# A change to a kernel

A Trainium2 kernel in raw Bass. Each change is traced through the code before it is run; then its result is given, and at the end why.

## The inputs

From the reference program:

~~~python
D_MODEL = 1024
BATCH = 1
SEQ = 256
DEPTH = 2
N_CONV_LAYERS = DEPTH // 2
N_MLA_LAYERS = DEPTH - N_CONV_LAYERS
CONV_WIDTH = 3
V_HEAD_DIM = 128
N_HEADS = D_MODEL // V_HEAD_DIM
QK_NOPE_DIM = 128
QK_ROPE_DIM = 64
KV_LORA_RANK = D_MODEL // 4
Q_LORA_RANK = 3 * D_MODEL // 8
D_FF = -(-8 * D_MODEL // (3 * 256)) * 256
ROPE_THETA = 10000.0
RMS_EPS = 1e-6
Q_BLOCK = 128
DEPTH_2 = 1
EPS = 1e-6
GRID_W = 64
D_MIX = D_MODEL
GLA_HEADS = 4
GLA_DK = 64
GLA_DV = 128
GLA_KEY_WIDTH = GLA_HEADS * GLA_DK
GLA_WIDTH = GLA_HEADS * GLA_DV
GLA_GATE_RANK = 16
GLA_GATE_NORM = 16.0
GLA_CHUNK = 64
ATT_HEADS = 8
ATT_KV_HEADS = 2
ATT_HEAD_DIM = 64
ATT_WIDTH = ATT_HEADS * ATT_HEAD_DIM
ATT_KV_WIDTH = ATT_KV_HEADS * ATT_HEAD_DIM
N_GROUPS = 8
EXPERTS_PER_GROUP = 8
N_EXPERTS = N_GROUPS * EXPERTS_PER_GROUP
TOP_K = 2
D_EXPERT = 512
MOE_BLOCK = 128
D_IN = 2336
_drawn_inputs = setup_inputs
def setup_inputs(seed=0):
    out = dict(first_inputs(seed))
    for name, value in second_inputs(seed + 1).items():
        if name != "x":
            out[name + "_2"] = value
    return out
def setup_inputs(seed=0):
    import zlib
    import numpy as np
    out = dict(_drawn_inputs(seed))
    spreads = {}
    factors = {'conv_ffn_norm_g': 3.571,
     'kv_norm_g': 6.471,
     'kv_latent_norm_g': 5.748,
     'mla_norm_g': 8.0,
     'mla_q_norm_g': 8.0,
     'mla_ffn_norm_g': 3.34,
     'gla_up_fwd_bias_2': 3.766,
     'gla_up_bwd_bias_2': 4.036,
     'gla_out_gain_2': 4.461,
     'q_norm_gain_2': 3.543,
     'k_norm_gain_2': 4.444,
     'att_out_gain_2': 4.831,
     'norm2_gain_2': 2.947,
     'b_group_2': 8.0,
     'b_expert_2': 7.219,
     'final_gain_2': 2.826}
    for name, (base, spread) in spreads.items():
        noise = np.random.default_rng([zlib.crc32(name.encode()), seed]).standard_normal(out[name].shape)
        drawn = base * np.exp(spread * noise) if base else spread * noise
        out[name] = __import__('jax').numpy.asarray(drawn.astype(out[name].dtype))
    for name, factor in factors.items():
        out[name] = (out[name] * factor).astype(out[name].dtype)
    return out
~~~

## The kernel

This version passes the check below. Parts that the changes do not touch are left out, as marked.

~~~python
import concourse.bass as bass
from concourse import mybir
import numpy as np
F32 = mybir.dt.float32
F32R = mybir.dt.float32r
I32 = mybir.dt.int32
U32 = mybir.dt.uint32
ALU = mybir.AluOpType
ACT = mybir.ActivationFunctionType
AX = mybir.AxisListType.X
P = 128
T = 256
TT = T // P
D = 1024
KD = D // P
EPS = 1e-6
# ... lines 17 to 19 left out
HEADS = 8
NOPE = 128
ROPE = 64
VD = 128
QR = 384
# ... lines 25 to 27 left out
AH, AKV, AD = 8, 2, 64
NG, EPG = 8, 8
NE = NG * EPG
DE = 512
CAP = 32
QUAD = P // CAP
BIG_NEG = -3.0e38
# ... lines 35 to 48 left out
U_WIN = U_FFN2 + N_FFN
N_WIN = 10
U_WOUT = U_WIN + N_WIN
U_MOE = U_WOUT + 4
# ... lines 53 to 70 left out
def shape_constants():
    c = np.zeros((P, NCONST), np.float32)
    def put(name, a):
        at, n = CONST[name]
# ... lines 75 to 87 left out
    for tt in range(TT):
        t = tt * P + p
        row, col = (t // 64).astype(np.float32), (t % 64).astype(np.float32)
        ang = np.concatenate([row[:, None] * inv, col[:, None] * inv], axis=1).astype(np.float32)
        at = CONST["ax_cos"][0] + 32 * tt
        c[:, at:at + 32] = np.cos(ang)
        at = CONST["ax_sin"][0] + 32 * tt
# ... lines 95 to 99 left out
def program(nc, a, consts_d, out):
    sems, chained = {}, {}
    def s(name):
        name = chained.get(name, name)
        if name not in sems:
            sems[name] = nc.alloc_semaphore(name)
        return sems[name]
    stages = {}
    for kind, runs in (
            ("acc", [(t, 2) for t in ("cv", "ffn1", "mla", "ffn2", "mix")]),
# ... lines 110 to 120 stand in the diff
                    ("mo", 2)]),
            ("h", [("cv", 3), ("ffn1", 3), ("mla", 3), ("ffn2", 3), ("mix", 3)])):
        base = 0
        for tag, n in runs:
            stages[f"{tag}_{kind}"] = (f"all_{kind}", base)
            base += n
    for sem, runs in (
            ("win_pe", [("logits", 1), ("aqT", 1), ("akT", 1), ("gscores", 1), ("kl_T", 1), ("kv", 1), ("own", 1), ("past", 1)]),
# ... lines 129 to 134 left out
    def mark(name, n):
        sem, base = stages.get(name, (name, 0))
        return s(sem), base + n
# ... lines 138 to 156 left out
    at = nc.lookup_mloc(x_slots).addr
# ... lines 158 to 161 left out
    small = sb("small", [P, 256])
    WORK = 14336
    work = sb("work", [P, WORK])
    ps = nc.alloc_psum_tensor("ps", [P, 8, 512], F32)
# ... lines 166 to 168 left out
    def const(name):
        at, n = CONST[name]
        return cst[:, at:at + n]
    ident = const("ident")
    def col(name, i=0):
        return pcol[:, ROWS[name] + i:ROWS[name] + i + 1]
    def wk(at, n):
        assert at + n <= WORK
        return work[:, at:at + n]
    def bank(b, n=512, at=0):
        return ps[:, b, at:at + n]
    def num(u, i=None):
        return u if i is None else i * RAW + u
    def load(sp, u, unit, i=None):
        src, n = unit
        if u >= RAW:
            sp.wait_ge(s("raw_read"), num(u - RAW + 1, i))
        sp.dma_start(raw[:, u % RAW, 0:n], src).then_inc(s(f"raw_full{u % RAW}"), 16)
    def load_pair(sp, q, unit):
        if q < 2:
            sp.wait_ge(s("raw_read"), U_WIN + (6, 8)[q])
        else:
            sp.wait_ge(s("used"), U_WIN + 6 + q)
        sp.dma_start(ring[:, pair_at(q) + 1, :], unit[0]).then_inc(s(f"raw_full{(U_WOUT + q) % RAW}"), 16)
    def pair_hi(act, q):
        u = U_WOUT + q
        act.wait_ge(s(f"raw_full{u % RAW}"), 16 * (u // RAW + 1))
        act.activation(w_pair[:, pair_at(q), :], ring[:, pair_at(q) + 1, :], ACT.Copy).then_inc(s("hi_done"), 1)
    def pair_lo(dve, q):
        dve.wait_ge(s("hi_done"), U_WOUT + q + 1)
        dve.tensor_tensor(w_pair[:, pair_at(q) + 1, :], ring[:, pair_at(q) + 1, :], w_pair[:, pair_at(q), :].bitcast(F32), ALU.subtract)\
            .then_inc(s("raw_read"), 1)
    def split_hi(act, u, n, i=None):
        rev = u // RAW + 1
        act.wait_ge(s(f"raw_full{u % RAW}"), 16 * rev if i is None else i * 16 + 16 * rev)
        if u >= SPLIT:
            act.wait_ge(s("used"), num(u - SPLIT + 1, i))
        act.activation(w_split[:, u % SPLIT, 0, 0:n], raw[:, u % RAW, 0:n], ACT.Copy).then_inc(s("hi_done"), 1)
    def split_lo(dve, u, n, i=None):
        dve.wait_ge(s("hi_done"), num(u + 1, i))
        dve.tensor_tensor(w_split[:, u % SPLIT, 1, 0:n], raw[:, u % RAW, 0:n],
                          w_split[:, u % SPLIT, 0, 0:n].bitcast(F32), ALU.subtract).then_inc(s("raw_read"), 1)
    def lo_half(dve, u, half):
        n = size[u] // 2
        at = slice(n * half, n * half + n)
        dve.wait_ge(s("hi_done"), u + 1)
        return dve.tensor_tensor(w_split[:, u % SPLIT, 1, at], raw[:, u % RAW, at], w_split[:, u % SPLIT, 0, at].bitcast(F32), ALU.subtract)
    def first_hi(act):
        half = UNIT // 2
        act.wait_ge(s("first_half"), 16)
        act.activation(w_split[:, 0, 0, 0:half], raw[:, 0, 0:half], ACT.Copy).then_inc(s("first_hi"), 1)
        act.wait_ge(s("raw_full0"), 16)
        act.activation(w_split[:, 0, 0, half:UNIT], raw[:, 0, half:UNIT], ACT.Copy).then_inc(s("hi_done"), 1)
    def first_lo(dve):
        half = UNIT // 2
# ... lines 224 to 241 left out
    def keep_busy(pe, n, b):
        for _ in range(n):
            pe.matmul(bank(b), zeros[:, :], zeros[:, None, :].broadcast_to([P, 4, P]), start=True, stop=True, skip_group_check=True)
    def by_channel(pe, u, out_bank, x, i=None, ready=None, halves=False):
# ... lines 246 to 258 left out
        last.then_inc(s("used"), 1)
# ... lines 260 to 262 left out
        for tt in tiles:
# ... lines 264 to 281 left out
        for tt in range(TT):
# ... lines 283 to 315 left out
    sel = sb("sel", [P, TT, P])
# ... lines 317 to 321 left out
    def dve_step(dve, ins):
        steps["dve"] += 1
        ins.then_inc(s("dve_steps"), 1)
        dve.wait_ge(s("dve_steps"), steps["dve"])
    XN = 0
    SQ = (2048, 8448)
    def square(act, tag, q, tt):
        name, value = mark(f"{tag}_ssq", q)
        if value:
            act.wait_ge(name, value)
        x = h[:, tt, :]
        act.activation(wk(SQ[tag == "n2"], D), x, ACT.Square, accum_out=small[:, tt:tt + 1]).then_inc(s("all_ssq"), 1)
    def norm_act(act, tag, after):
        for tt in range(TT):
            act.wait_ge(*after(tt))
            square(act, tag, tt, tt)
    def tile_rstd_pool(pool, tag, q, tt):
        pool.wait_ge(*mark(f"{tag}_mean", q + 1))
        pool.tensor_tensor(small[:, 4 + tt:5 + tt], small[:, 2 + tt:3 + tt], const("half")[:, 0:1], ALU.pow).then_inc(s("all_rstd"), 1)
    def norm_pool(pool, tag):
        for tt in range(TT):
            tile_rstd_pool(pool, tag, tt, tt)
    def tile_rstd_dve(dve, tag, q, tt):
        dve.wait_ge(*mark(f"{tag}_ssq", q + 1))
        dve.tensor_scalar(small[:, 2 + tt:3 + tt], small[:, tt:tt + 1], 1.0 / D, EPS, ALU.mult, ALU.add).then_inc(s("all_mean"), 1)
# ... lines 347 to 350 left out
        for tt in range(TT):
            tile_rstd_dve(dve, tag, tt, tt)
            normed_rows(dve, tt)
    def norm_pe(pe, tag):
        for tt in range(TT):
            pe.wait_ge(*mark(f"{tag}_xn", tt + 1))
            for k in range(KD):
                last = pe.transpose(bank(k // 2, P, (k % 2) * T + tt * P), wk(XN + tt * D + k * P, P), ident)
                if tt == TT - 1 and k % 2:
                    last.then_inc(s("all_T"), 1)
    def turn_rows(pe, prev, tag, tt, ks):
# ... lines 362 to 368 stand in the diff
    def other_rows(pe, prev, tag):
        for ks in (range(4), range(4, KD)):
            turn_rows(pe, prev, tag, 1, ks)
    def squares_act(act, prev, tag, tt):
        act.wait_ge(*mark(f"{prev}_h", (1, 3)[tt]))
        square(act, tag, tt, tt)
    def add_sums(dve, units_done, prev, split=None):
        for q in range(3):
            if split is not None and q % 2 == 0:
                last = lo_half(dve, split, q // 2)
                if q:
                    last.then_inc(s("raw_read"), 1)
            tt, at, n = ((0, 0, D), (1, 0, 512), (1, 512, 512))[q]
            if q < 2:
                dve.wait_ge(*mark(f"{prev}_acc", q + 1))
            else:
                dve.wait_ge(s("used"), units_done)
            src = ps[:, 4 + 2 * tt + at // 512:4 + 2 * tt + (at + n) // 512, :].rearrange("p b n -> p (b n)")
            dve.tensor_tensor(h[:, tt, at:at + n], h[:, tt, at:at + n], src, ALU.add).then_inc(s("all_h"), 1)
    def both_rstd_dve(dve, tag):
        dve.wait_ge(*mark(f"{tag}_ssq", 2))
        dve.tensor_scalar(small[:, 2:4], small[:, 0:2], 1.0 / D, EPS, ALU.mult, ALU.add).then_inc(s("all_mean"), 1)
        dve.wait_ge(*mark(f"{tag}_rstd", 1))
    def both_rstd_pool(pool, tag, at=4):
        pool.wait_ge(*mark(f"{tag}_mean", 1))
        pool.tensor_tensor(small[:, at:at + 2], small[:, 2:4], const("half")[:, 0:1].broadcast_to([P, 2]), ALU.pow).then_inc(s("all_rstd"), 1)
# ... lines 395 to 397 left out
        for tt in range(TT):
# ... lines 399 to 402 left out
        for tt in range(TT):
# ... lines 404 to 476 left out
    def conv_out(pe, j, u):
        pe.wait_ge(s("cv_alo"), j + 1)
        last = by_token(pe, u, ACC, (aT_hi[:, j % 2], aT_lo[:, j % 2]), [0, 1], 2, D, 512, False, j == JC - 1,
                        between=first_rows(pe, "cv", "ffn1") if j == JC - 1 else None)
        last.then_inc(s("used"), 1)
    def conv_act(act):
# ... lines 483 to 488 left out
        for j in range(JC):
            u = conv_first_unit(j)
            def a_hi():
                act.wait_ge(s("cv_y"), 2 * j + 2)
                if j >= 2:
                    act.wait_ge(s("used"), conv_out_unit(j - 2) + 1)
                act.activation(aT_hi[:, j % 2].rearrange("p f t -> p (f t)"), wk(CV + 2048, 512), ACT.Copy)\
                    .then_inc(s("cv_ahi"), 1)
            act.wait_ge(s("used"), u + 1)
            if j:
                act.wait_ge(s("cv_z"), j)
            act.activation(wk(CV, 512), bank(conv_bank(j, 0)), ACT.Copy).then_inc(s("cv_c"), 1)
# ... lines 501 to 513 left out
    def conv_dve(dve):
# ... lines 515 to 523 left out
        for j in range(JC):
# ... lines 525 to 528 left out
            def each(op):
                for f in range(2):
                    last = op(f)
                dve_step(dve, last)
# ... lines 533 to 539 left out
            dve.wait_ge(s("used"), u + 2)
# ... lines 541 to 548 left out
            dve.wait_ge(s("used"), u + 3)
# ... lines 550 to 554 left out
            if j == ROWS_AT:
# ... lines 556 to 559 left out
                dve.tensor_tensor(gain, gain, pcol[:, ROWS["final_norm"]:ROWS["final_norm"] + KD], ALU.mult).then_inc(s("norm1_gain"), 1)
# ... lines 561 to 570 left out
    def ffn_pe(pe, n, base):
        t = f"ffn{n}"
        prev, after = (("cv", "mla"), ("mla", "n1"))[n - 1]
# ... lines 574 to 582 left out
        def down(u, slot_j, jj, i=None, last_block=False):
# ... lines 584 to 586 left out
            last.then_inc(s("used"), 1)
# ... lines 588 to 593 left out
    def ffn_act(act, n, base, prev, gain):
# ... lines 595 to 602 left out
        def a_hi(slot_j, jj, used, i=None):
            act.wait_ge(s(f"{t}_a"), jj)
            if used is not None:
                act.wait_ge(s("used"), num(used, i))
# ... lines 607 to 620 left out
    def ffn_dve(dve, n, base, gain, prev):
# ... lines 622 to 631 left out
        def gate(u, parity, jj0, i=None):
            dve.wait_ge(s("used"), num(u + 1, i))
# ... lines 634 to 636 left out
        def gated(u, parity, jj, jj0, i=None):
            dve.wait_ge(s("used"), num(u + 2, i))
# ... lines 639 to 663 left out
    def rstd_dve(dve, tag, groups, at, n):
# ... lines 665 to 667 left out
        last.then_inc(s("all_mean"), 1)
# ... lines 669 to 688 left out
        for tt in range(TT):
# ... lines 690 to 695 left out
        for c, src in ((c1, ang), (c2, r), (c3, r)):
# ... lines 697 to 806 left out
        def out_unit(q, tiles=range(TT)):
            pe.wait_ge(s("at_lo"), 2 * q + 2)
            last = by_token(pe, u + 10 + q, ACC, xT, [2 * q, 2 * q + 1], 2, D, 512, q == 0, q == 3,
                            between=first_rows(pe, "mla", "ffn2") if q == 3 else None, tiles=tiles)
# ... lines 811 to 820 left out
        for tt in range(TT):
# ... lines 822 to 829 left out
        for half in range(2):
# ... lines 831 to 912 left out
        for half in range(2):
# ... lines 914 to 941 left out
        for tt in range(TT):
# ... lines 943 to 950 left out
        for tt in range(TT):
# ... lines 952 to 956 left out
        for tt in range(TT):
# ... lines 958 to 1027 left out
        dve.tensor_scalar(small[:, 2:4], small[:, 0:2], 1.0 / D, EPS, ALU.mult, ALU.add).then_inc(s("all_mean"), 1)
        for tt in range(TT):
# ... lines 1030 to 1034 left out
        dve.tensor_scalar(small[:, 22:24], small[:, 20:22], 1.0 / D, EPS, ALU.mult, ALU.add).then_inc(s("all_mean"), 1)
        for tt in range(TT):
# ... lines 1037 to 1045 left out
        for tt in range(TT):
# ... lines 1047 to 1051 left out
        pool.tensor_tensor(small[:, 24:26], small[:, 22:24], const("half")[:, 0:1].broadcast_to([P, 2]), ALU.pow).then_inc(s("all_rstd"), 1)
# ... lines 1053 to 1101 left out
        for tt in range(TT):
# ... lines 1103 to 1146 left out
        for tt in range(TT):
# ... lines 1148 to 1167 left out
        for tt in range(TT):
# ... lines 1169 to 1181 left out
        for tt in range(TT):
# ... lines 1183 to 1197 left out
        act_step(act, act.activation(blk(5), blk(3), ACT.Exp, scale=-1.0))
# ... lines 1199 to 1202 left out
        for tt in range(TT):
# ... lines 1204 to 1212 left out
        act.activation(blk(6), blk(2), ACT.Exp, scale=-1.0).then_inc(s("e"), 1)
# ... lines 1214 to 1217 left out
        for tt in range(TT):
# ... lines 1219 to 1225 left out
        for at, first, n in parts:
# ... lines 1227 to 1229 left out
        for at, first, n in parts:
# ... lines 1231 to 1233 left out
        dve.tensor_scalar(small[:, 170:190], small[:, 88:108], 1.0 / AD, EPS, ALU.mult, ALU.add).then_inc(s("all_mean"), 1)
# ... lines 1235 to 1256 left out
        for tt in range(TT):
# ... lines 1258 to 1262 left out
        for tt in range(TT):
# ... lines 1264 to 1266 left out
    def qk_scaled_pool(pool):
        pool.wait_ge(*mark("qkn_rstd", 1))
        groups = wk(QK, 1280).rearrange("p (g c) -> p g c", c=AD)
        pool.tensor_tensor(groups, groups, small[:, 190:210][:, :, None].broadcast_to([P, 20, AD]), ALU.mult).then_inc(s("qk"), 1)
    def win_dve(dve):
# ... lines 1272 to 1278 left out
        dve.wait_ge(s("rb"), rb_turns["n1"])
        dve.wait_ge(s("used"), u + 4)
        dve.tensor_tensor(work[0:16, ZT:ZT + 512].rearrange("p (z t) -> p z t", z=2), ps[0:16, 6, :].rearrange("p (z t) -> p z t", z=2),
                          rb[0:16, None, :].broadcast_to([16, 2, T]), ALU.mult).then_inc(s("zt"), 1)
# ... lines 1283 to 1288 left out
        dve.wait_ge(s("used"), u + 6)
# ... lines 1290 to 1294 left out
            dve.tensor_tensor_scan(chunks(5, 0)[:, g, :], const("ones")[:, 0:CH], chunks(2, 0)[:, g, :], 0.0, ALU.mult, ALU.add)
            last = dve.tensor_tensor_scan(chunks(4, 1)[:, g, :], const("ones")[:, 0:CH], chunks(2, 1)[:, g, :], 0.0, ALU.mult, ALU.add)
# ... lines 1297 to 1333 left out
    def gla_masked_dve(dve):
        dve.wait_ge(s("mask_room"), 1)
        dve.wait_ge(*mark("gscores", 1))
        for d in range(2):
            for half in range(2):
# ... lines 1339 to 1341 left out
                for par in range(2):
                    dst = work[rows, A[(3, 7)[d]]:A[(3, 7)[d]] + 1024].rearrange("p (g c) -> p g c", c=2 * P)[:, :, par * P + 64 * half:par * P + 64 * half + 64]
                    src = ps[rows, 6 + par, 256 * d:256 * d + 256].rearrange("p (g c) -> p g c", c=64)
# ... lines 1345 to 1369 left out
        for tt in range(TT):
# ... lines 1371 to 1381 left out
    def gqa_pe(pe):
# ... lines 1383 to 1389 left out
        def turned(v):
            if v:
                pe.wait_ge(s("apt_read"), v)
            for kk in range(TT):
                for tt in range(TT):
                    last = pe.transpose(bank(P_BANK, P, T * kk + P * tt), xw(PB2 + 512 * (v % 2) + T * tt + P * kk, P), ident)
            last.then_inc(s("aprobs_T"), 1)
# ... lines 1397 to 1405 left out
        def w_out(q):
            by_token(pe, U_WOUT + q, ACC, oT, [2 * q, 2 * q + 1], 2, D, 512, q == 0, q == 3,
                     between=first_rows(pe, "mix", "n2") if q == 3 else None).then_inc(s("used"), 1)
# ... lines 1409 to 1435 left out
        first_w_out(0).then_inc(s("used"), 1)
# ... lines 1437 to 1447 left out
    def gla_rstd_pool(pool):
        for tt in range(TT):
            pool.wait_ge(*mark("g_mean", tt + 1))
            pool.tensor_tensor(small[:, 80 + 4 * tt:84 + 4 * tt], small[:, 72 + 4 * tt:76 + 4 * tt],
                               const("half")[:, 0:1].broadcast_to([P, 4]), ALU.pow).then_inc(s("all_rstd"), 1)
    def gqa_act(act):
        for t in range(AH + 1):
            if t < AH:
# ... lines 1456 to 1459 left out
                for tt in range(TT):
                    last = act.activation(xw(PB2 + 512 * (t % 2) + T * tt, T), bank(t % 2, T, T * tt), ACT.Exp,
                                          bias=small[:, m + tt:m + tt + 1], scale=AD ** -0.5,
                                          accum_out=small[:, m + 2 + tt:m + 3 + tt])
                last.then_inc(s("aexps"), 1)
            if t == 4:
                act.wait_ge(*mark("past", 1))
                act.activation(blk(0), ps[:, 6:8, :].rearrange("p b n -> p (b n)"), ACT.Copy).then_inc(s("past_read"), 1)
            if t >= 1:
# ... lines 1469 to 1472 left out
                act.activation(xw(PT2 + 512 * (v % 2), 512), bank(P_BANK), ACT.Copy).then_inc(s("apt_read"), 1)
            if t == 1:
                act.wait_ge(*mark("kl_T", 1))
                act.activation(blk(6), ps[:, 4:6, :].rearrange("p b n -> p (b n)"), ACT.Copy).then_inc(s("klt"), 1)
            if t == 4:
                for tt in range(TT):
# ... lines 1479 to 1481 left out
                    last.then_inc(s("all_ssq"), 1)
# ... lines 1483 to 1486 left out
        for tt in range(TT):
            last = act.activation(wk(A[2] + 512 * tt, 512), xw(OA + 512 * tt, 512), ACT.Square, accum_out=small[:, 164 + tt:165 + tt])
        last.then_inc(s("all_ssq"), 1)
        pair_hi(act, 2)
        operand_act(act, "mo", "on_T", [(ON_BANK, 2), (ON_BANK + 1, 2)], lambda k: col("att_out", k), oT, first=4)
    def gqa_dve(dve):
# ... lines 1493 to 1502 left out
        def gla_mean(tt):
            dve.wait_ge(*mark("g_ssq", tt + 1))
            dve.tensor_scalar(small[:, 72 + 4 * tt:76 + 4 * tt], small[:, 64 + 4 * tt:68 + 4 * tt], 1.0 / DV, EPS, ALU.mult, ALU.add)\
                .then_inc(s("all_mean"), 1)
# ... lines 1507 to 1535 left out
        for tt in range(TT):
# ... lines 1537 to 1539 left out
        operand_dve(dve, "mo", [(ON_BANK, 2), (ON_BANK + 1, 2)], lambda k: col("att_out", k), oT, first=4)
    XT2, XSTAT = 5120, 4096
    LG, EL, EM = 7168, 7328, 7456
    ONE = 7584
    AA, GATE, RANK, TMP = 7840, 7968, 8096, 8240
    TSEL = 7168
    GU, SI, AT, YS, ST = 8448, 8704, 8832, 9088, 9600
    N2 = 248
# ... lines 1548 to 1643 stand in the diff
        dve.wait_ge(s("gsum"), 2)
        dve.wait_ge(s("vexp"), 2)
        dve_step(dve, dve.tensor_scalar(by_tile(32), by_tile(31), 1.0, None, ALU.add))
        dve.reciprocal(by_tile(33), by_tile(32))
        dve_step(dve, dve.reciprocal(by_tile(34), by_tile(9)))
        dve_step(dve, dve.tensor_tensor(by_tile(36), by_tile(33), by_tile(34), ALU.mult))
        dve_step(dve, dve.tensor_tensor(by_tile(37), by_tile(36), by_tile(31), ALU.mult))
        for tt in range(TT):
            last = dve.tensor_scalar(wk(GATE + NE * tt, NE), wk(ONE + 128 * tt, NE), by_tile(36)[:, tt, :], None, ALU.mult)
        dve_step(dve, last)
        for tt in range(TT):
# ... lines 1655 to 1661 stand in the diff
            last = dve.tensor_scalar(small[:, 131 + q:132 + q], small[:, 130:131], float(CAP * (q + 1)), None, ALU.is_gt)
        dve_step(dve, last)
        dve_step(dve, dve.tensor_reduce(small[:, 140:141], small[:, 131:131 + more], AX, ALU.add))
        dve_step(dve, dve.tensor_scalar(small[:, 141:142], small[:, 140:141], 1.0, None, ALU.add))
        dve.tensor_copy(rounds_i[:, :], small[:, 141:142]).then_inc(s("rounds"), 1)
    T_BANK, X_BANK = 2, 3
    def round_count(eng):
        return eng.value_load(rounds_i[0:1, 0:1], min_val=1, max_val=T // CAP)
# ... lines 1670 to 1711 left out
        at = RAW + 2 * ((U_WOUT + 1 + k - 6) % SPLIT)
# ... lines 1713 to 1715 left out
        at = (wk(XT2, D), wk(XT2 + D, D), frow[:, :], late_consts[:, :])[k]
# ... lines 1717 to 1728 left out
    def moe_sp(sp):
        def first_free(k):
            if k == 0:
                sp.wait_ge(s("raw_read"), U_WOUT)
            elif k == 2:
                sp.wait_ge(*mark("osum", 2))
            elif k in (3, 7):
                sp.wait_ge(s("used"), U_WOUT)
            elif k == 4:
                sp.wait_ge(*mark("on_T", 2))
            else:
                sp.wait_ge(s("used"), U_WOUT + 1 + (1, 5, 8, 6).index(k) if k < 9 else U_MOE)
        def whole(d, at):
            sp.dma_start(slot_of(d), a["moe_units"][bass.ds(at, 1)].rearrange("a p (u n) -> p (a u) n", u=2)).then_inc(landed(d), 16)
        def apart(r):
# ... lines 1744 to 1754 stand in the diff
        def refill(r, d):
            sp.wait_ge(s("moe_read"), r * DOUBLES + last_in(d) + 1)
            whole(d, d)
        def one_round(r):
            if not isinstance(r, int):
# ... lines 1760 to 1775 left out
            sp.dma_start(frow[:, :], a["final_gain_2"][None, :].broadcast_to([P, D])).then_inc(s("rows_loaded"), 16)
# ... lines 1777 to 1788 left out
    def moe_pe(pe):
# ... lines 1790 to 1793 left out
        def up_like(at, d, b, lane, half):
# ... lines 1795 to 1800 left out
            for k in range(4):
                for j in range(QUAD):
                    last = pe.matmul(ps[CAP * j:CAP * j + CAP, b, 0:BLK], xstat[:, 4 * half + k, CAP * lane:CAP * lane + CAP],
                                     w[k][:, j // 2, BLK * (j % 2):BLK * (j % 2) + BLK], start=half == k == 0, stop=half == 1 and k == 3,
                                     skip_group_check=True)
            last.then_inc(s("moe_read"), 1)
        def down_part(w, ks, b, par):
            for k in ks:
                for j in range(QUAD):
                    last = pe.matmul(ps[CAP * j:CAP * j + CAP, b, 0:BLK], astat[par][:, k % 2, k // 2, :], w[:, k, BLK * j:BLK * j + BLK],
                                     start=k == 0, stop=k == 3, skip_group_check=True)
# ... lines 1812 to 1815 left out
        def gather(quad, half, b):
            if half == 0:
                pe.wait_ge(s("sel"), quad + 1)
            for k in range(4 * half, 4 * half + 4):
                for tt in range(TT):
# ... lines 1821 to 1826 stand in the diff
            for c in range(2):
                pe.transpose(bank(b, P, P * c), wk(GU + P * c, P), ident)
            for tt in range(TT):
                last = pe.transpose(bank(b, P, 2 * P + P * tt), wk(TSEL + 256 * par + P * tt, P), ident)
            last.then_inc(s("gu_T"), 1)
        def combine(par, final=False):
            for tt in range(TT):
                for j in range(QUAD):
                    rows = slice(CAP * j, CAP * j + CAP)
                    at = ST + 256 * par + P * tt
                    last = pe.matmul(bank(4 + j, BLK, BLK * tt), work[rows, at:at + P], work[rows, YS + BLK * par:YS + BLK * par + BLK],
                                     start=False, stop=True, skip_group_check=True)
            if final:
                last.then_inc(s("combined"), 1)
        def step(e, E, quad, q, more, at):
            d, par, lane = 3 * q - 1, q % 2, q % QUAD
            if lane == 0:
                pe.wait_ge(s("xa"), quad + 1)
# ... lines 1845 to 1849 left out
            if lane == 0:
                pe.wait_ge(s("xd"), quad + 1)
            up_like(at, d + 1, par, lane, 1)
            if more and lane >= 2:
                if lane == 3:
                    pe.wait_ge(s("xa"), quad + 2)
                gather(quad + 1, lane - 2, X_BANK)
            pe.wait_ge(s("a_mul"), E)
# ... lines 1858 to 1869 stand in the diff
            n = None
            if isinstance(r, int):
                pe.wait_ge(s("rounds"), 1)
                n = round_count(pe)
            one_step(step, r, NE - 2, False)
            at, q = (r, LOOPS), NE - 1 - LOOPS * LOOP
            d = 3 * q - 1
            up_like(at, d, 1, QUAD - 1, 0)
# ... lines 1878 to 1880 left out
            up_like(at, d + 1, 1, QUAD - 1, 1)
# ... lines 1882 to 1895 left out
    def moe_act(act):
        act.activation(small[:, 250:251], cst[:, 0:1], ACT.Silu)
        act.sem_inc(s("y_out"), 1)
        def x_half(quad):
            act.wait_ge(s("x_first"), quad + 1)
# ... lines 1901 to 1903 left out
        def gu_out(at, d, par):
            act.wait_ge(s("moe_read"), doubles_before(at, d + 2))
            act.activation(wk(GU, BLK), bank(par, BLK), ACT.Copy).then_inc(s("gu_read"), 1)
        def turned(E, par, b):
            act.wait_ge(s("gu_T"), E + 1)
            act.activation(wk(ST + 256 * par, 256), bank(b, 256, 256), ACT.Copy)
            act.activation(wk(SI, 128).rearrange("p (c j m) -> p c j m", c=2, j=2),
                           bank(b, 256).rearrange("p (c s j m) -> p c s j m", c=2, s=2, j=2)[:, :, 0, :, :], ACT.Silu).then_inc(s("si"), 1)
        def y_out(at, d, par, b):
            act.wait_ge(s("moe_read"), doubles_before(at, d + 1))
            act.activation(wk(YS + BLK * par, BLK), bank(b, BLK), ACT.Copy).then_inc(s("y_out"), 1)
# ... lines 1915 to 1940 left out
        def last_out(done):
            act.wait_ge(s("moe_read"), done * DOUBLES)
            act.activation(wk(YS + BLK, BLK), bank(0, BLK), ACT.Copy).then_inc(s("y_out"), 1)
# ... lines 1944 to 1950 left out
    def moe_dve(dve):
        gain2 = pcol[:, ROWS["norm2"] + 4:ROWS["norm2"] + 8]
        def column(at, e, tt, n=1):
# ... lines 1954 to 1956 left out
        def select(e, quad):
            for tt in range(TT):
                chosen = dve.tensor_tensor(sel[:, tt, :].rearrange("p (j m) -> p j m", j=QUAD),
                                           const("iota")[:, None, 1:CAP + 1].broadcast_to([P, QUAD, CAP]),
                                           column(RANK, e, tt, QUAD)[:, :, None].broadcast_to([P, QUAD, CAP]), ALU.is_equal)
            chosen.then_inc(s("chosen"), 1)
            dve.wait_ge(s("chosen"), quad + 1)
            for tt in range(TT):
                last = dve.tensor_scalar(sel[:, tt, :], sel[:, tt, :], small[:, N2 + tt:N2 + tt + 1], None, ALU.mult)
            last.then_inc(s("sel"), 1)
# ... lines 1967 to 1972 left out
        def x_half(quad, b):
            dve.wait_ge(s("x_second"), quad + 1)
            dve.tensor_tensor(xstat[:, 4:8, :], bank(b).rearrange("p (k m) -> p k m", k=4),
                              gain2[:, :, None].broadcast_to([P, 4, P]), ALU.mult).then_inc(s("xd"), 1)
# ... lines 1977 to 1980 left out
        def step(e, E, quad, q, more, at):
            par, lane = q % 2, q % QUAD
            if more and lane == 2:
                select(e + 2, quad + 1)
            a_mul(E - 1, 1 - par, T_BANK)
            places(e, par)
            if more and lane == 3:
# ... lines 1988 to 1994 stand in the diff
            places(0, 0)
            for e in range(1, FIRST_STEP):
                one_step(step, r, e, True)
            expert_loop(dve, r, step)
            n = None
            if isinstance(r, int):
# ... lines 2001 to 2006 left out
            dve.tensor_scalar(wk(RANK, 2 * NE), wk(RANK, 2 * NE), -float(CAP), None, ALU.add).then_inc(s("next_ranks"), 1)
# ... lines 2008 to 2015 left out
    def end_act(act, n):
        act.wait_ge(s("combined"), n + 1)
        for tt in range(TT):
            for part in range(2):
                if (tt, part) != (0, 0):
                    act.wait_ge(s("gained_out"), 1 if tt == 0 else 2)
                act.activation(part_of(wk(SQ[0] + D * tt, D), part), part_sums(tt, part), ACT.Square, scale=1.0 / 32,
                               accum_out=small[:, 2 * part + tt:2 * part + tt + 1]).then_inc(s("all_ssq"), 1)
        act.wait_ge(*mark("end_rstd", TT))
        act.activation(h[:, 1, HALF:D], h[:, 1, HALF:D], ACT.Copy, scale=small[:, 7:8]).then_inc(s("result_act"), 1)
        act.wait_ge(s("result_act"), 1)
        act.dma_start(out[0, P:T, HALF:D], h[:, 1, HALF:D]).then_inc(s("stored"), 16)
    def end_pool(pool):
        for tt in range(TT):
            pool.wait_ge(*mark("end_mean", tt + 1))
            pool.tensor_tensor(small[:, 6 + tt:7 + tt], small[:, 4 + tt:5 + tt], const("half")[:, 0:1], ALU.pow).then_inc(s("all_rstd"), 1)
    def end_dve(dve, n):
        def gained(part):
            dve.tensor_tensor(part_of(h[:, 1, :], part), part_sums(1, part), part_of(frow[:, :], part), ALU.mult).then_inc(s("gained_out"), 1)
        def mean(tt):
            dve.wait_ge(*mark("end_ssq", 2 * tt + 2))
            dve.scalar_tensor_tensor(small[:, 4 + tt:5 + tt], small[:, tt:tt + 1], EPS, small[:, 2 + tt:3 + tt], ALU.add, ALU.add)                .then_inc(s("all_mean"), 1)
# ... lines 2038 to 2057 left out
    rowp = sb("rowp", [P, 2 * AD + NG + NE])
    pos_i = sb("pos_i", [P, TT], I32)
    top_i = sb("top_i", [P, 32], U32)
# ... lines 2061 to 2063 left out
    with nc.Block() as block:
# ... lines 2065 to 2107 left out
        def _(pool):
# ... lines 2109 to 2117 left out
            pool.dma_start(wr[:, :, 0:NG], rows_by_chunk(a["w_group_2"][0])).then_inc(s("params"), 16)
            pool.dma_start(wr[:, :, NG:NG + NE], rows_by_chunk(a["w_expert_2"][0])).then_inc(s("params"), 16)
            for at, n, src in ((0, AD, "q_norm_gain_2"), (AD, AD, "k_norm_gain_2"), (2 * AD, NG, "b_group_2"),
                               (2 * AD + NG, NE, "b_expert_2")):
                pool.dma_start(rowp[:, at:at + n], a[src].broadcast_to([P, n])).then_inc(s("rowp"), 16)
            for t in ("ffn1", "mla"):
                both_rstd_pool(pool, t)
            rstd_pool(pool, "latq", 12, 2)
            rstd_pool(pool, "latkv", 16, 2)
            both_rstd_pool(pool, "ffn2")
            pool.wait_ge(*mark("mla_h", 3))
            pool.dma_start(wk(GROW, D), a["final_norm_g"][None, :].broadcast_to([P, D])).then_inc(s("grow"), 16)
            rope_tabs_pool(pool)
            end1_pool(pool)
            qk_rope_pool(pool)
            rstd_pool(pool, "qkn", 170, 20)
            qk_scaled_pool(pool)
# ... lines 2135 to 2141 stand in the diff
            act.dma_start(cst[:, 0:N_EYE], consts_d[:, 0:N_EYE]).then_inc(s("ident_loaded"), 16)
            load_rows(act, FIRST_ROWS)
            conv_act(act)
            ffn_act(act, 1, U_FFN1, "cv", lambda k: col("ffn1_norm", k))
            mla_act(act)
            ffn_act(act, 2, U_FFN2, "mla", lambda k: col("ffn2_norm", k))
# ... lines 2148 to 2180 left out
def packed_weights(v):
# ... lines 2182 to 2193 left out
    plain, turned = heads[:, :, 0:NOPE].reshape(QR, HEADS * NOPE), heads[:, :, NOPE:].reshape(QR, HEADS * ROPE)
# ... lines 2195 to 2236 left out
~~~

## The check

Each version is built for the chip and then run in the instruction-level simulator with its race detector on. The run must end, and the outputs must be finite and agree with the reference within bounds. A version can fail by a data race, a semaphore race, a deadlock, NaN or inf, wrong values, a read of memory that it has not written, or a refusal by the build. The simulator fills memory that was never written with NaN and refuses most reads of bytes that still belong to an earlier tile.

## Change 1, to the kernel above

~~~diff
--- before.py
+++ after.py
@@ -110,11 +110,11 @@
             ("ssq", [("cv", 2), ("ffn1", 2), ("mla", 2), ("latq", 1), ("latkv", 1), ("ffn2", 2), ("end1", 2), ("n1", 2), ("g", 2), ("a", 1),
                      ("n2", 2), ("end", 4)]),
             ("mean", [("cv", 2), ("ffn1", 1), ("mla", 1), ("latq", 1), ("latkv", 1), ("ffn2", 1), ("end1", 1), ("n1", 1), ("qkn", 1), ("g", 2),
-                      ("a", 1), ("n2", 1), ("end", 2)]),
+                      ("a", 1), ("n2", 2), ("end", 2)]),
             ("rstd", [("cv", 2), ("ffn1", 1), ("mla", 1), ("latq", 1), ("latkv", 1), ("ffn2", 1), ("end1", 1), ("n1", 1), ("qkn", 1), ("g", 2),
-                      ("a", 1), ("n2", 1), ("end", 2)]),
+                      ("a", 1), ("n2", 2), ("end", 2)]),
             ("xn", [("cv", 2)]),
-            ("T", [("cv", 4), ("ffn1", 4), ("mla", 4), ("ffn2", 4), ("n1", 4), ("n2", 4)]),
+            ("T", [("cv", 4), ("ffn1", 4), ("mla", 4), ("ffn2", 4), ("n1", 4), ("n2", 8)]),
             ("hi", [("cvx", 4), ("ffn1x", 4), ("mlaq", 4), ("mlax", 4), ("cq", 2), ("cl", 1), ("ffn2x", 4), ("n1x", 4), ("og", 2),
                     ("mo", 2)]),
             ("lo", [("cvx", 4), ("ffn1x", 4), ("mlaq", 4), ("mlax", 4), ("cq", 2), ("cl", 1), ("ffn2x", 4), ("n1x", 4), ("og", 2),
@@ -362,7 +362,7 @@
         pe.wait_ge(*mark(f"{prev}_h", 1 if tt == 0 else 2 + ks[0] // 4))
         for k in ks:
             last = pe.transpose(bank(k // 2, P, (k % 2) * T + tt * P), h[:, tt, k * P:k * P + P], ident)
-            if tt and k % 2:
+            if (tt or tag == "n2") and k % 2:
                 last.then_inc(s("all_T"), 1)
     def first_rows(pe, prev, tag):
         return lambda: turn_rows(pe, prev, tag, 0, range(KD))
@@ -1548,96 +1548,137 @@
     BLK = D // QUAD
     xstat = wk(XSTAT, 1024).rearrange("p (k m) -> p k m", m=P)
     astat = [wk(AT + 128 * b, 128).rearrange("p (c j m) -> p c j m", c=2, m=CAP) for b in range(2)]
-    RANK_BANK, COUNT_BANK = 3, 2
+    RANK_BANK, COUNT_BANK = 0, 2
+    N2_SUM, N2_MEAN = 252, 254
     def residual(pe, parts):
         for j in parts:
             for tt in range(TT):
                 pe.matmul(bank(4 + j, BLK, BLK * tt), ident, h[:, tt, BLK * j:BLK * j + BLK], start=tt == 0, stop=True, skip_group_check=True)
     def router_pe(pe):
-        other_rows(pe, "mix", "n2")
-        for tt in range(TT):
+        def logits(tt):
             for k in range(KD):
-                if tt == 0 and k % 2 == 0:
-                    pe.wait_ge(s(("xt2_act", "xt2_dve")[k // 2 % 2]), k // 4 + 1)
+                if k % 2 == 0:
+                    pe.wait_ge(s(("xt2_act", "xt2_dve")[k // 2 % 2]), 2 * tt + k // 4 + 1)
                 last = pe.matmul(bank(4 + tt, NG + NE), wk(XT2 + T * k + P * tt, P), wr[:, k, :], start=k == 0, stop=k == KD - 1,
                                  skip_group_check=True)
-        last.then_inc(s("rlogits"), 1)
+            last.then_inc(s("rlogits"), 1)
+        pe.wait_ge(s("xt2_act"), 1)
+        pe.wait_ge(s("xt2_dve"), 1)
+        turn_rows(pe, "mix", "n2", 1, range(4))
+        logits(0)
+        turn_rows(pe, "mix", "n2", 1, range(4, KD))
+        logits(1)
         residual(pe, (2, 3))
-        pe.wait_ge(s("gmax"), 1)
-        residual(pe, (0, 1))
-        keep_busy(pe, 4, 1)
+        a0, a1 = wk(AA, NE), wk(AA + NE, NE)
         pe.wait_ge(s("choices"), 1)
-        a0, a1 = wk(AA, NE), wk(AA + NE, NE)
-        pe.matmul(bank(RANK_BANK, NE), const("before"), a0, start=True, stop=True, skip_group_check=True)
+        pe.matmul(bank(RANK_BANK, NE), const("before"), a0, start=True, stop=True, skip_group_check=True).then_inc(s("ranks"), 1)
         pe.matmul(bank(RANK_BANK, NE, NE), const("ones"), a0, start=True, stop=False, skip_group_check=True)
+        pe.wait_ge(s("logits_read"), 1)
+        residual(pe, (0,))
+        keep_busy(pe, 2, 1)
+        pe.wait_ge(s("choices"), 2)
         pe.matmul(bank(RANK_BANK, NE, NE), const("before"), a1, start=False, stop=True, skip_group_check=True).then_inc(s("ranks"), 1)
         pe.matmul(bank(COUNT_BANK, NE), const("ones"), a0, start=True, stop=False, skip_group_check=True)
         pe.matmul(bank(COUNT_BANK, NE), const("ones"), a1, start=False, stop=True, skip_group_check=True).then_inc(s("ranks"), 1)
-        keep_busy(pe, 6, 1)
+        keep_busy(pe, 2, 1)
     def router_act(act):
-        squares_act(act, "mix", "n2", 0)
-        for b in (0, 2):
-            act.wait_ge(*mark("n2_T", b + 1))
+        def squares(tt):
+            act.wait_ge(*mark("mix_h", (1, 3)[tt]))
+            name, value = mark("n2_ssq", tt)
+            act.wait_ge(name, value)
+            act.activation(wk(SQ[1], D), h[:, tt, :], ACT.Square, accum_out=small[:, N2_SUM + tt:N2_SUM + tt + 1]).then_inc(s("all_ssq"), 1)
+        def turned(tt, b):
+            act.wait_ge(*mark("n2_T", 4 * tt + b + 1))
             for q in range(2):
-                last = act.activation(wk(XT2 + 512 * b + T * q, T), bank(b, T, T * q), ACT.Copy, scale=col("norm2", 2 * b + q))
+                last = act.activation(wk(XT2 + 512 * b + T * q + P * tt, P), bank(b, P, T * q + P * tt), ACT.Copy, scale=col("norm2", 2 * b + q))
             last.then_inc(s("xt2_act"), 1)
-        squares_act(act, "mix", "n2", 1)
-        act.wait_ge(s("gmax"), 1)
+        squares(0)
+        turned(0, 0)
+        turned(0, 2)
+        turned(1, 0)
+        squares(1)
+        turned(1, 2)
         for tt in range(TT):
             m = 40 * tt
+            act.wait_ge(s("gmax"), tt + 1)
             act.activation(wk(TMP + 16 * tt, NG), wk(LG + 72 * tt, NG), ACT.Exp, bias=small[:, m + 8:m + 9],
                            accum_out=small[:, m + 9:m + 10]).then_inc(s("gsum"), 1)
-        act.wait_ge(s("vdiff"), 1)
         for tt in range(TT):
             m = 40 * tt
+            act.wait_ge(s("vdiff"), tt + 1)
             act.activation(small[:, m + 31:m + 32], small[:, m + 30:m + 31], ACT.Exp).then_inc(s("vexp"), 1)
     def router_dve(dve):
-        add_sums(dve, U_WOUT + 4, "mix")
-        for b in (1, 3):
-            dve.wait_ge(*mark("n2_T", b + 1))
+        def add_part(q):
+            tt, at, n = ((0, 0, D), (1, 0, 512), (1, 512, 512))[q]
+            if q < 2:
+                dve.wait_ge(*mark("mix_acc", q + 1))
+            else:
+                dve.wait_ge(s("used"), U_MOE)
+            src = ps[:, 4 + 2 * tt + at // 512:4 + 2 * tt + (at + n) // 512, :].rearrange("p b n -> p (b n)")
+            dve.tensor_tensor(h[:, tt, at:at + n], h[:, tt, at:at + n], src, ALU.add).then_inc(s("all_h"), 1)
+        def turned(tt, b):
+            dve.wait_ge(*mark("n2_T", 4 * tt + b + 1))
             for q in range(2):
-                last = dve.tensor_scalar(wk(XT2 + 512 * b + T * q, T), bank(b, T, T * q), col("norm2", 2 * b + q), None, ALU.mult)
+                last = dve.tensor_scalar(wk(XT2 + 512 * b + T * q + P * tt, P), bank(b, P, T * q + P * tt), col("norm2", 2 * b + q), None, ALU.mult)
             last.then_inc(s("xt2_dve"), 1)
-        both_rstd_dve(dve, "n2")
-        dve.wait_ge(s("rlogits"), 1)
+        def mean(tt):
+            dve.wait_ge(*mark("n2_ssq", tt + 1))
+            dve.tensor_scalar(small[:, N2_MEAN + tt:N2_MEAN + tt + 1], small[:, N2_SUM + tt:N2_SUM + tt + 1], 1.0 / D, EPS, ALU.mult, ALU.add)\
+                .then_inc(s("all_mean"), 1)
+        add_part(0)
+        add_part(1)
+        turned(0, 1)
+        turned(0, 3)
+        mean(0)
+        add_part(2)
+        turned(1, 1)
+        mean(1)
+        turned(1, 3)
         iota = const("iota")
-        lg, el = wk(LG, 144).rearrange("p (t n) -> p t n", t=TT), wk(EL, 16)
-        top = top_i[:, :].rearrange("p (t n) -> p t n", t=TT)
-        tiles = range(TT)
-        em = [wk(EM + 64 * tt, 64).rearrange("p (j g) -> p j g", g=NG) for tt in tiles]
-        one_group = wk(TMP + 32, 16).rearrange("p (t g) -> p t g", t=TT)
-        def each(op):
-            for tt in tiles:
-                last = op(tt)
-            dve_step(dve, last)
-        each(lambda tt: dve.scalar_tensor_tensor(lg[:, tt, :], bank(4 + tt, NG + NE), small[:, N2 + tt:N2 + tt + 1], rowp[:, 128:200],
-                                                 ALU.mult, ALU.add))
-        each(lambda tt: dve.max(by_tile(0, 8)[:, tt, :], lg[:, tt, 0:NG]))
-        dve.tensor_scalar(by_tile(8), by_tile(0), -1.0, None, ALU.mult).then_inc(s("gmax"), 1)
-        each(lambda tt: dve.max_index(top[:, tt, 0:8], by_tile(0, 8)[:, tt, :], lg[:, tt, 0:NG]))
-        dve_step(dve, dve.tensor_copy(by_tile(24), top[:, :, 0:1]))
-        dve_step(dve, dve.tensor_tensor(one_group, iota[:, None, 0:NG].broadcast_to([P, TT, NG]), by_tile(24).broadcast_to([P, TT, NG]),
-                                        ALU.is_equal))
-        for tt in tiles:
-            last = dve.tensor_tensor(em[tt], lg[:, tt, NG:72].rearrange("p (g j) -> p j g", g=NG),
-                                     one_group[:, tt, None, :].broadcast_to([P, EPG, NG]), ALU.mult)
-        dve_step(dve, last)
-        dve_step(dve, dve.tensor_reduce(el, wk(EM, 128).rearrange("p (j g) -> p j g", g=NG), AX, ALU.add))
-        each(lambda tt: dve.max(by_tile(16, 8)[:, tt, :], el[:, 8 * tt:8 * tt + 8]))
-        each(lambda tt: dve.max_index(top[:, tt, 8:16], by_tile(16, 8)[:, tt, :], el[:, 8 * tt:8 * tt + 8]))
-        dve_step(dve, dve.tensor_copy(by_tile(26, 2), top[:, :, 8:10]))
-        dve_step(dve, dve.scalar_tensor_tensor(by_tile(28, 2), by_tile(24).broadcast_to([P, TT, 2]), float(EPG), by_tile(26, 2),
-                                               ALU.mult, ALU.add))
-        ones = wk(ONE, 256).rearrange("p (t c n) -> p t c n", t=TT, c=2)
-        dve_step(dve, dve.tensor_tensor(ones, iota[:, None, None, :].broadcast_to([P, TT, 2, NE]),
-                                        by_tile(28, 2)[:, :, :, None].broadcast_to([P, TT, 2, NE]), ALU.is_equal))
-        chosen = wk(AA, 128)
-        dve.tensor_tensor(chosen.rearrange("p (t n) -> p t n", t=TT), ones[:, :, 0, :], ones[:, :, 1, :], ALU.add)\
-            .then_inc(s("choices"), 1)
-        dve.tensor_tensor(by_tile(30), by_tile(17), by_tile(16), ALU.subtract).then_inc(s("vdiff"), 1)
-        dve.wait_ge(s("choices"), 1)
-        dve.wait_ge(s("ranks"), 1)
-        dve_step(dve, dve.scalar_tensor_tensor(wk(RANK, 128), bank(RANK_BANK, 128), 1.0, chosen, ALU.add, ALU.mult))
+        def choose(tt):
+            m = 40 * tt
+            at = lambda c, n=1: small[:, m + c:m + c + n]
+            lg, em = wk(LG + 72 * tt, 72), wk(EM + 64 * tt, NE)
+            other, top = wk(TMP + 32 + NG * tt, NG), top_i[:, 16 * tt:16 * tt + 16]
+            dve.wait_ge(s("rlogits"), tt + 1)
+            dve.wait_ge(*mark("n2_rstd", tt + 1))
+            dve.scalar_tensor_tensor(lg, bank(4 + tt, NG + NE), small[:, N2 + tt:N2 + tt + 1], rowp[:, 128:200], ALU.mult, ALU.add)\
+                .then_inc(s("logits_read"), 1)
+            dve.wait_ge(s("logits_read"), tt + 1)
+            dve_step(dve, dve.max(at(0, 8), lg[:, 0:NG]))
+            dve_step(dve, dve.max_index(top[:, 0:8], at(0, 8), lg[:, 0:NG]))
+            dve_step(dve, dve.tensor_copy(at(24), top[:, 0:1]))
+            dve_step(dve, dve.tensor_scalar(other, iota[:, 0:NG], at(24), 1.0, ALU.is_equal, ALU.subtract))
+            dve_step(dve, dve.scalar_tensor_tensor(em.rearrange("p (g j) -> p g j", g=NG), other[:, :, None].broadcast_to([P, NG, EPG]), -BIG_NEG,
+                                                   lg[:, NG:72].rearrange("p (g j) -> p g j", g=NG), ALU.mult, ALU.add))
+            dve_step(dve, dve.max(at(16, 8), em))
+            dve_step(dve, dve.max_index(top[:, 8:16], at(16, 8), em))
+            dve_step(dve, dve.tensor_copy(at(28, 2), top[:, 8:10]))
+            ones = wk(ONE + 2 * NE * tt, 2 * NE).rearrange("p (c n) -> p c n", c=2)
+            dve_step(dve, dve.tensor_tensor(ones, iota[:, None, 0:NE].broadcast_to([P, 2, NE]), at(28, 2)[:, :, None].broadcast_to([P, 2, NE]),
+                                            ALU.is_equal))
+            dve.tensor_tensor(wk(AA + NE * tt, NE), ones[:, 0, :], ones[:, 1, :], ALU.add).then_inc(s("choices"), 1)
+        def gates(tt):
+            m = 40 * tt
+            at = lambda c, n=1: small[:, m + c:m + c + n]
+            dve.tensor_scalar(at(8), at(0), -1.0, None, ALU.mult).then_inc(s("gmax"), 1)
+            dve.tensor_tensor(at(30), at(17), at(16), ALU.subtract).then_inc(s("vdiff"), 1)
+        def first_select(tt):
+            dve.wait_ge(s("choices"), tt + 1)
+            dve.wait_ge(s("ranks"), tt + 1)
+            dve_step(dve, dve.scalar_tensor_tensor(wk(RANK + NE * tt, NE), bank(RANK_BANK, NE, NE * tt), 1.0, wk(AA + NE * tt, NE), ALU.add, ALU.mult))
+            dve.tensor_tensor(sel[:, tt, :].rearrange("p (j m) -> p j m", j=QUAD), iota[:, None, 1:CAP + 1].broadcast_to([P, QUAD, CAP]),
+                              wk(RANK + NE * tt, QUAD)[:, :, None].broadcast_to([P, QUAD, CAP]), ALU.is_equal)\
+                .then_inc(s(("first_chosen", "chosen")[tt]), 1)
+            dve.wait_ge(s(("first_chosen", "chosen")[tt]), 1)
+            dve.tensor_scalar(sel[:, tt, :], sel[:, tt, :], small[:, N2 + tt:N2 + tt + 1], None, ALU.mult)\
+                .then_inc(s(("sel_first", "sel")[tt]), 1)
+        choose(0)
+        choose(1)
+        first_select(0)
+        first_select(1)
+        gates(0)
+        gates(1)
     def by_tile(at, n=1):
         return small[:, 0:80].rearrange("p (t c) -> p t c", c=40)[:, :, at:at + n]
     def choices_dve(dve):
@@ -1655,7 +1696,7 @@
             last = dve.scalar_tensor_tensor(wk(GATE + NE * tt, NE), wk(ONE + 128 * tt + NE, NE), by_tile(37)[:, tt, :],
                                             wk(GATE + NE * tt, NE), ALU.mult, ALU.add)
         dve_step(dve, last)
-        dve.wait_ge(s("ranks"), 2)
+        dve.wait_ge(s("ranks"), 3)
         dve_step(dve, dve.tensor_reduce(small[:, 130:131], bank(COUNT_BANK, NE), AX, ALU.max))
         more = T // CAP - 1
         for q in range(more):
@@ -1744,11 +1785,11 @@
             def chunk(dst, k, n):
                 sp.dma_start(dst, a["moe_units"][APART, :, D * k:D * (k + n)]).then_inc(landed(APART), 16)
             if isinstance(r, int):
-                sp.wait_ge(s("rlogits"), 1)
+                sp.wait_ge(s("rlogits"), TT)
             chunk(wk(XT2, 2 * D), 0, 2)
             chunk(late_consts[:, :], 3, 1)
             if isinstance(r, int):
-                sp.wait_ge(s("choices"), 1)
+                sp.wait_ge(s("choices"), TT)
             else:
                 sp.wait_ge(s("rows_loaded"), r * 16)
             chunk(frow[:, :], 2, 1)
@@ -1821,6 +1862,14 @@
                     last = pe.matmul(bank(b, P, (k % 4) * P), h[:, tt, P * k:P * k + P], sel[:, tt, :],
                                      start=tt == 0, stop=tt == 1, skip_group_check=True)
             last.then_inc(s(("x_first", "x_second")[half]), 1)
+        def first_gather(tt):
+            pe.wait_ge(s(("sel_first", "sel")[tt]), 1)
+            for half, b in enumerate((X_BANK, 1)):
+                for k in range(4 * half, 4 * half + 4):
+                    last = pe.matmul(bank(b, P, (k % 4) * P), h[:, tt, P * k:P * k + P], sel[:, tt, :],
+                                     start=tt == 0, stop=tt == 1, skip_group_check=True)
+                if tt:
+                    last.then_inc(s(("x_first", "x_second")[half]), 1)
         def turn(E, par, b):
             pe.wait_ge(s("gu_read"), E + 1)
             pe.wait_ge(s("tsel"), E + 1)
@@ -1858,12 +1907,19 @@
             down(at, d + 2, T_BANK, 1 - par)
         def one_round(r):
             g, quad = r * NE, r * QUADS
-            gather(quad, 0, X_BANK)
-            gather(quad, 1, 1)
+            if isinstance(r, int):
+                first_gather(0)
+                first_gather(1)
+            else:
+                gather(quad, 0, X_BANK)
+                gather(quad, 1, 1)
             pe.wait_ge(s("xa"), quad + 1)
             up_like((r, 0), 0, 0, 0, 0)
             pe.wait_ge(s("xd"), quad + 1)
             up_like((r, 0), 1, 0, 0, 1)
+            if isinstance(r, int):
+                pe.wait_ge(s("logits_read"), TT)
+                residual(pe, (1,))
             for e in range(1, FIRST_STEP):
                 one_step(step, r, e, True)
             expert_loop(pe, r, step)
@@ -1988,7 +2044,8 @@
                 x_half(quad + 1, X_BANK)
         def one_round(r):
             g, quad = r * NE, r * QUADS
-            select(0, quad)
+            if not isinstance(r, int):
+                select(0, quad)
             x_half(quad, 1)
             if isinstance(r, int):
                 choices_dve(dve)
@@ -2135,7 +2192,10 @@
             mask_room_pool(pool)
             gla_rstd_pool(pool)
             rstd_pool(pool, "a", 166, 2)
-            both_rstd_pool(pool, "n2", N2)
+            for tt in range(TT):
+                pool.wait_ge(*mark("n2_mean", tt + 1))
+                pool.tensor_tensor(small[:, N2 + tt:N2 + tt + 1], small[:, N2_MEAN + tt:N2_MEAN + tt + 1], const("half")[:, 0:1], ALU.pow)\
+                    .then_inc(s("all_rstd"), 1)
             end_pool(pool)
         @block.scalar
         def _(act):
~~~

### Trace

1. The diff, hunk by hunk.
 - Stage table: `n2` becomes 2 in `mean` and `rstd`, and 8 in `T`.
 - `turn_rows`: for tag `n2`, tile 0 also increments `all_T`.
 - Router: `RANK_BANK` 3→0, and new `N2_SUM`/`N2_MEAN` at `small` 252/254. PE, ACT and DVE now work per tile, with `rlogits`, `logits_read`, `choices`, `ranks`, `gmax` and `vdiff` counted per tile. `first_select` fills `sel` and increments `sel_first`/`sel`.
 - `choices_dve`: `ranks` 2→3.
 - `moe_sp`: waits `rlogits` and `choices` at TT.
 - `moe_pe`: `first_gather`, its use in round 0, and a later `residual(pe, (1,))`.
 - `moe_dve`: `select(0, quad)` is skipped in round 0.
 - Pool: per-tile `pow` into `N2 + tt`.

2. Does the `T` count add up? `first_rows(pe, "mix", "n2")` runs `turn_rows` with tt=0 over range(8), so k=1,3,5,7 give 4 increments. The two tt=1 calls give 2 each. The total is 8, as the table says. Readers wait for `4 * tt + b + 1`: tile 0 bank 0 at 1, tile 1 bank 3 at 8. Increments sit on the odd k of each bank, so both of its transposes precede them. This matches.

3. Can tile 1's transposes hit a bank still being read for tile 0? PE waits `xt2_act`≥1 and `xt2_dve`≥1 before range(4), which covers banks 0 and 1. Those counts come from `turned(0, 0)` on ACT and `turned(0, 1)` on DVE, the readers of those banks. Before range(4, KD), `logits(0)` has waited for 2 and 2, so banks 2 and 3 have been read. Closed by those waits.

4. Is there a cycle? DVE runs add_part 0 and 1, turned(0,1), turned(0,3), mean(0), add_part(2). mean(0) needs ssq 1 from ACT's squares(0), which needs mix_h 1 and, besides that, only ACT's own earlier squares. add_part(2) needs `used` at U_MOE, set by w_out(3) before the router. Then mix_h 3 releases ACT's squares(1) and PE's second half. ACT's turned(1,0) needs n2_T 5, which PE issues after mix_h 2 and the two xt2 waits. mean(1) needs squares(1), which follows turned(1,0). No cycle appears.

5. Banks 4 to 7. logits(0) writes bank 4 after PE saw mix_h 2, so add_part(0) is done with banks 4 and 5. logits(1) writes bank 5 while choose(0) may read bank 4. residual (2, 3) comes after mix_h 3. residual (0,) waits `logits_read` 1, and residual (1,) waits TT. Its place before `one_step` keeps it ahead of any combine in a step. Orderly.

6. Router arithmetic. `other` is 0 for the chosen group and -1 elsewhere, so `em` is the logit or about -3e38, which is finite. `max_index` over 64 group-major values returns the expert number directly, so `at(28, 2)` holds the two experts. `at(16)`, `at(17)` and `at(0)` are written before `gates` reads them, and ACT waits `gmax` and `vdiff` per tile. `small` columns 252 to 255 fit the 256 allocated. Each dependent DVE pair here is separated by `dve_step` or a semaphore wait. Nothing wrong.

7. Rank bank. PE issues `before·a0` into bank 0 columns 0–63 (ranks 1), then `ones·a0` with start=True into columns 64–127, and after choices 2 `before·a1` with start=False (ranks 2). Does the second start spoil the first result? It clears bits only, and columns 0–63 are never added to again. Columns 64–127 have their bits set by the second matmul, so the third adds. The values are right.

8. Timing on that same bank. `first_select(0)` waits only `choices`≥1 and `ranks`≥1, then reads bank 0 columns 0–63. The third matmul is released by choices 2, which is the increment of the DVE instruction just ahead of that read. Nothing printed orders the read against this write to bank 0 in the same quadrants. The Trainium skill's PSUM page says a TensorE write and a VectorE read of one bank and quadrant collide even at disjoint columns. This is a possible bank conflict, dependent on overlap in time; the bytes themselves are disjoint.

9. `first_gather`, run by hand. With tt=0, half=0, b=X_BANK=3, four matmuls all have `start=tt == 0` true:
 - k=0 writes columns 0–127 of bank 3 and sets their bits.
 - k=1 starts again. The PSUM page states that a first matmul clears the bits of the whole 2 KiB bank in the quadrants written. Output partitions are all 128, so the bits of columns 0–127 go to 0, and columns 128–255 are set.
 - k=2 clears those and sets 256–383. k=3 clears those and sets 384–511.
 
 Bank 1 goes the same way with k=4..7. After tile 0, only k=3 and k=7 keep their bits.

10. Now tt=1, with start False. k=0 writes columns 0–127 where the bits are clear: it overwrites, and the tile 0 partial sum is lost. The same holds for k=1, 2, 4, 5 and 6. Only k=3 and k=7 add. Was the old form exposed? `gather` loops k outside and tt inside, so each k's two matmuls were adjacent and the add came before the next start. The reversed nesting in `first_gather` breaks that. `skip_group_check=True` is set on these matmuls.

11. Can lost data be harmless? `sel[:, 0, :]` is one-hot times rstd for tile 0 tokens, and a slot filled from tile 0 gets zero from tile 1. For the first quad of experts, every such slot therefore has features zeroed in six of eight chunks of 128. x_half scales these into `xstat` and the experts consume them. About half the routed tokens of experts 0–3 in round 0 get wrong outputs, finite and large in error. PE order is fixed, so this occurs on every schedule.

12. Remaining places. `chosen` and `sel` each reach 1 in round 0, so later `select(e + 2, quad + 1)` counts stay in step. `ranks` 3 is the count-bank matmul. SP waits rlogits 2 before overwriting XT2, after both logits groups have read it. Pool's pow reads `N2_MEAN + tt` after its mean; `rstd` totals agree. These hold.

13. Weighing. The reversed accumulation of steps 9–11 is certain: six of eight gathered chunks lose tile 0, giving finite wrong values. The bank 0 overlap of step 8 would be met earlier, but it depends on timing and on a bank-level check, since the bytes are disjoint. The certain fault ranks first, so the forecast is a run that ends with outputs beyond the bounds, with a bank conflict as the second possibility.

Verdict before the run: it gives wrong values (chance of passing: 3 in 100).

### Result

The version failed with a data race.

~~~text
PsumBankConflict: PSUM bank conflict (core 0): DVE READ(ps) and the earlier PE WRITE(ps) both use PSUM bank 0, partitions 0-31, and nothing orders them: the earlier instruction is PE instruction #4698 and engine DVE is only synchronized with PE instructions through #4697.
Prior Instruction I-6273 :  PE Matmult out=[dt.float32@ps_set+64:[[4096, 128], [1, 64]]] in=[dt.float32@work_set+7840:[[14336, 128], [1, 64]], dt.float32@cst_set+322:[[1186, 128], [1, 128]]] start_tensor_calc=True stop_tensor_calc=False tile_size=(128, 128) tile_position=(0, 0) 
Current Instruction I-2700 : DVE TensorScalarPtr wait:S[ranks]>=1 out=[dt.float32@work_set+8096:[[14336, 128], [1, 64]]] in=[dt.float32@ps_set:[[4096, 128], [1, 64]], 1, dt.float32@work_set+7840:[[14336, 128], [1, 64]]] op0=AluOpType.add reverse0=False op1=AluOpType.mult reverse1=False apply_transpose=False is_tensor_scalar_addr=False is_scalar_tensor_tensor=True is_tensor_tensor_scan=False negate_second_output=False  update:S[dve_steps]++1
~~~

## Trying a fix

Step 8 found this: PE #4698 is `ones` times `a0` in bank 0 columns 64–127, and I-2700 reads columns 0–63 after only `ranks` 1. Each tile's ranks need their own bank. The lost sums of steps 9–11 need one start per gathered bank.

~~~diff
--- before.py
+++ after.py
@@ -1549,5 +1549,5 @@
     xstat = wk(XSTAT, 1024).rearrange("p (k m) -> p k m", m=P)
     astat = [wk(AT + 128 * b, 128).rearrange("p (c j m) -> p c j m", c=2, m=CAP) for b in range(2)]
-    RANK_BANK, COUNT_BANK = 0, 2
+    RANK_BANK, COUNT_BANK = (3, 0), 2
     N2_SUM, N2_MEAN = 252, 254
     def residual(pe, parts):
@@ -1572,11 +1572,11 @@
         a0, a1 = wk(AA, NE), wk(AA + NE, NE)
         pe.wait_ge(s("choices"), 1)
-        pe.matmul(bank(RANK_BANK, NE), const("before"), a0, start=True, stop=True, skip_group_check=True).then_inc(s("ranks"), 1)
-        pe.matmul(bank(RANK_BANK, NE, NE), const("ones"), a0, start=True, stop=False, skip_group_check=True)
+        pe.matmul(bank(RANK_BANK[0], NE), const("before"), a0, start=True, stop=True, skip_group_check=True).then_inc(s("ranks"), 1)
+        pe.matmul(bank(RANK_BANK[1], NE), const("ones"), a0, start=True, stop=False, skip_group_check=True)
         pe.wait_ge(s("logits_read"), 1)
         residual(pe, (0,))
         keep_busy(pe, 2, 1)
         pe.wait_ge(s("choices"), 2)
-        pe.matmul(bank(RANK_BANK, NE, NE), const("before"), a1, start=False, stop=True, skip_group_check=True).then_inc(s("ranks"), 1)
+        pe.matmul(bank(RANK_BANK[1], NE), const("before"), a1, start=False, stop=True, skip_group_check=True).then_inc(s("ranks"), 1)
         pe.matmul(bank(COUNT_BANK, NE), const("ones"), a0, start=True, stop=False, skip_group_check=True)
         pe.matmul(bank(COUNT_BANK, NE), const("ones"), a1, start=False, stop=True, skip_group_check=True).then_inc(s("ranks"), 1)
@@ -1667,5 +1667,5 @@
             dve.wait_ge(s("choices"), tt + 1)
             dve.wait_ge(s("ranks"), tt + 1)
-            dve_step(dve, dve.scalar_tensor_tensor(wk(RANK + NE * tt, NE), bank(RANK_BANK, NE, NE * tt), 1.0, wk(AA + NE * tt, NE), ALU.add, ALU.mult))
+            dve_step(dve, dve.scalar_tensor_tensor(wk(RANK + NE * tt, NE), bank(RANK_BANK[tt], NE), 1.0, wk(AA + NE * tt, NE), ALU.add, ALU.mult))
             dve.tensor_tensor(sel[:, tt, :].rearrange("p (j m) -> p j m", j=QUAD), iota[:, None, 1:CAP + 1].broadcast_to([P, QUAD, CAP]),
                               wk(RANK + NE * tt, QUAD)[:, :, None].broadcast_to([P, QUAD, CAP]), ALU.is_equal)\
@@ -1868,5 +1868,5 @@
                 for k in range(4 * half, 4 * half + 4):
                     last = pe.matmul(bank(b, P, (k % 4) * P), h[:, tt, P * k:P * k + P], sel[:, tt, :],
-                                     start=tt == 0, stop=tt == 1, skip_group_check=True)
+                                     start=tt == 0 and k % 4 == 0, stop=tt == 1, skip_group_check=True)
                 if tt:
                     last.then_inc(s(("x_first", "x_second")[half]), 1)
~~~

Tile 0's ranks sit in bank 3, read before `sel_first` lets the gather write there; tile 1's sit in bank 0, read after `ranks` 2 and before `sel`. One start per gathered bank clears its bits, so tile 0 overwrites and tile 1 adds, as `residual` already relies on. No count or space changes. The remaining risk is a fault in the rounds after the reported instruction, partly in left-out lines; a pass is likelier. Chance of passing: 83 in 100.

The patched version passed the check.

The run confirms that the simulator accepts both mends together, simulator only, not on a chip; neither hunk was tested alone. The patch cures both faults and keeps the per-tile split. Four details of the try need correcting. "Step 8 found this" is partly false: step 8 blamed the third matmul, `before·a1`. "Each tile's ranks need their own bank" is too strong: waiting for `ranks` 2 before the first read would also order it. That the lost sums "need one start per gathered bank" is too strong as well: `gather` starts once for each `k` and keeps its sums, because it adds tile 1 before the next start. And `residual` relies only on the one start per bank and on the overwrite where a bit is clear; its two tiles take different columns, so nothing is added within it.

## Why change 1 failed

An increment covers the matmul that carries it and what precedes it in queue order, nothing behind it. The check asks for an order by bank and partitions, so disjoint columns do not help. Before the change, `ranks` 1 sat on the last rank matmul in the bank, and the counts had bank 2.

The Trainium skill's PSUM page says a TensorE write and a VectorE read overlapping in one bank and quadrant raise `PSUM_COLLISION`, even at disjoint columns, and can return wrong data. So on a chip the read can come back wrong if the two overlap in time; whether they do was not run.

The second fault follows from that page's other rule: a starting matmul clears the written bits of its whole bank in the quadrants it writes, so a sum left open there is later overwritten.

The trace in hindsight. Step 8 saw the bank 0 conflict but blamed `before·a1`, released by `choices` 2. That pair is also unordered, yet the reported write is `ones·a0`, which step 8 passed over. It also called the conflict "dependent on overlap in time". The checker asks whether an order exists, so the refusal does not hang on timing.

Step 13 built on that and ranked the `first_gather` fault first, although `first_gather(0)` waits for `sel_first`, which DVE raises only after the rank read. Step 13 itself said the race would be met earlier; it set that aside because of the timing it had assumed, so the verdict named wrong values instead of the race.

The fault of steps 9–11 stands on the whole-bank clearing, but the failing run stopped before reaching it, so its effect was not run. The patched version does not have it: `start=tt == 0 and k % 4 == 0` is true only for tile 0 and the first k of each bank.

To carry over. When a wait is moved to an earlier matmul of a sequence in one PSUM bank, list every later TensorE write to that bank and quadrant and see that each is ordered before or after the read: an increment covers nothing issued after it, and disjoint columns do not separate the accesses.
